# A change to a kernel

A Trainium2 kernel in Tile. Each change is traced through the code before it is run; then its result is given, and at the end why.

## The inputs

From the reference program:

~~~python
D_MODEL = 1024
BATCH = 1
SEQ = 2048
DEPTH = 1
HEAD_DIM = 64
ATT_HEADS = 8
ATT_KV_HEADS = 2
ATT_GROUP = ATT_HEADS // ATT_KV_HEADS
ATT_WIDTH = ATT_HEADS * HEAD_DIM
KV_WIDTH = ATT_KV_HEADS * HEAD_DIM
WINDOW = 128
BLOCK = 128
RWKV_HEADS = 8
RWKV_WIDTH = RWKV_HEADS * HEAD_DIM
DECAY_LORA = 64
AAA_LORA = 64
MV_LORA = 32
GATE_LORA = 128
MIX_WIDTH = ATT_WIDTH + RWKV_WIDTH
ATT_IN = ATT_WIDTH + 2 * KV_WIDTH
RWKV_IN_SIZES = (RWKV_WIDTH, RWKV_WIDTH, RWKV_WIDTH, DECAY_LORA, AAA_LORA, GATE_LORA)
SHIFT_WIDTH = sum(RWKV_IN_SIZES)
IN_WIDTH = ATT_IN + SHIFT_WIDTH
D_FF = 2816
CONV_WIDTH = 3
RMS_EPS = 1e-5
LNX_EPS = 64e-5
NEG_INF = -1e30
kernel_name = "hymba_swa_sink_alibi_rwkv7_convglu"
_first_inputs = setup_inputs
_narrow_inputs = setup_inputs
~~~

The reference program's inputs, by name, type and shape:

~~~text
x: float32 [1, 2048, 1024]
norm1_g: float32 [1, 1024]
w_in: float32 [1, 1024, 2560]
attn_sinks: float32 [1, 8]
shift_mu: float32 [1, 1792]
w0: float32 [1, 512]
w2: float32 [1, 64, 512]
a0: float32 [1, 512]
a2: float32 [1, 64, 512]
g2: float32 [1, 128, 512]
k_k: float32 [1, 512]
k_a: float32 [1, 512]
r_k: float32 [1, 512]
lnx_g: float32 [1, 512]
lnx_b: float32 [1, 512]
v0: float32 [0, 512]
v1: float32 [0, 512, 32]
v2: float32 [0, 32, 512]
w_out: float32 [1, 1024, 1024]
norm2_g: float32 [1, 1024]
ffn_w_gate: float32 [1, 1024, 2816]
ffn_w_up: float32 [1, 1024, 2816]
conv_w: float32 [1, 3, 2816]
conv_b: float32 [1, 2816]
ffn_w_down: float32 [1, 2816, 1024]
final_g: float32 [1024]
~~~

## The kernel

This version passes the check below. Parts that the changes do not touch are left out, as marked.

~~~python
import math
from contextlib import ExitStack
import concourse.bass as bass
import concourse.tile as tile
from concourse import mybir
from concourse.bass import ds
from concourse.masks import make_identity
from concourse._compat import with_exitstack
F32 = mybir.dt.float32
F32R = mybir.dt.float32r
AF = mybir.ActivationFunctionType
ALU = mybir.AluOpType
# ... lines 13 to 15 left out
P = 128
T = 2048
D = 1024
NK = D // P
BLK = 512
NBLK = T // BLK
# ... lines 22 to 24 left out
NPAIR = 4
C = 64
NCH = BLK // C
# ... lines 28 to 42 left out
):
# ... lines 44 to 57 left out
    def act(*args, **kw):
        in_order("act", nc.scalar.activation(*args, **kw))
# ... lines 60 to 64 left out
    tt = ordered("tensor_tensor")
    stt = ordered("scalar_tensor_tensor")
    tsc = ordered("tensor_scalar")
    vcopy = ordered("tensor_copy")
# ... lines 69 to 73 left out
    def f32(ap):
        return ap.bitcast(F32)
# ... lines 76 to 89 left out
    n1g = chan(norm1_g[0], NK, "n1g")
# ... lines 91 to 95 left out
    w_in3 = w_in[0].rearrange("(k p) c -> p k c", p=P)
# ... lines 97 to 100 left out
        act(sq, xt, AF.Square, scale=1.0 / 32.0, accum_out=ms)
# ... lines 102 to 105 left out
    def mm3(ps, passes, first=True, last=True):
# ... lines 107 to 111 left out
    with ExitStack() as A:
        acon = A.enter_context(tc.tile_pool(name="acon", bufs=1))
        hp = A.enter_context(tc.tile_pool(name="hp", bufs=1))
        wp = A.enter_context(tc.tile_pool(name="wp", bufs=2))
        sp = A.enter_context(tc.tile_pool(name="sp", bufs=2))
        tp = A.enter_context(tc.tile_pool(name="tp", bufs=1))
        pp = A.enter_context(tc.tile_pool(name="pp", bufs=2))
        ap_ = A.enter_context(tc.tile_pool(name="attn", bufs=1))
        ps_mm = A.enter_context(tc.tile_pool(name="ps_mm", bufs=2, space=PSUM))
        ps_pre = A.enter_context(tc.tile_pool(name="ps_pre", bufs=2, space=PSUM))
        ps_at = A.enter_context(tc.tile_pool(name="ps_at", bufs=2, space=PSUM))
        ps_ch = A.enter_context(tc.tile_pool(name="ps_ch", bufs=1, space=PSUM))
# ... lines 124 to 127 left out
        def tmp512(name, dt=F32, n=BLK):
            return tp.tile([P, n], dt, tag="t", name=name, bufs=3)
        def fin512(name):
            return tp.tile([P, BLK], F32, tag="f", name=name, bufs=2)
        def pre(name):
            return ps_pre.tile([P, BLK], F32, tag="pre", name=name)
        lwh = acon.tile([P, RW], F32R, name="lwh")
        lwl = acon.tile([P, RW], F32R, name="lwl")
        lgh = acon.tile([P, RW], F32R, name="lgh")
        lgl = acon.tile([P, RW], F32R, name="lgl")
        def lora_weights():
            lw32 = tmp512("lw32")
            nc.scalar.dma_start(out=lw32[0:64], in_=w2[0])
            nc.scalar.dma_start(out=lw32[64:128], in_=a2[0])
            act(lwh, lw32, AF.Copy)
            nc.gpsimd.tensor_tensor(out=lwl, in0=lw32, in1=f32(lwh), op=ALU.subtract)
            lg32 = tmp512("lg32")
            nc.scalar.dma_start(out=lg32, in_=g2[0])
            act(lgh, lg32, AF.Copy)
            nc.gpsimd.tensor_tensor(out=lgl, in0=lg32, in1=f32(lgh), op=ALU.subtract)
        carry = acon.tile([P, 2, 14], F32, name="carry")
        nc.vector.memset(carry, 0.0)
        w0h = achan(w0[0], 4, "w0h")
        a0h = achan(a0[0], 4, "a0h")
        kk_ = achan(k_k[0], 4, "kk_")
        ka_ = achan(k_a[0], 4, "ka_")
        rk_ = achan(r_k[0], 4, "rk_")
        lxg = achan(lnx_g[0], 4, "lxg")
        lxb = achan(lnx_b[0], 4, "lxb")
        sinkb = acon.tile([P, 8], F32, name="sinkb")
        nc.gpsimd.dma_start(out=sinkb, in_=attn_sinks[0:1, :].broadcast_to([P, 8]))
        nkk = acon.tile([P, 4], F32, name="nkk")
        hka = acon.tile([P, 4], F32, name="hka")
        oka = acon.tile([P, 4], F32, name="oka")
# ... lines 162 to 168 stand in the diff
        bias = acon.tile([P, 256], F32, name="bias")
        kTh = acon.tile([P, 5, P], F32R, name="kTh")
        kTl = acon.tile([P, 5, P], F32R, name="kTl")
        vth = acon.tile([P, 5, P], F32R, name="vth")
        vtl = acon.tile([P, 5, P], F32R, name="vtl")
        NE = 3
        Es = [acon.tile([P, NCH, C + 1], F32, name=f"E{i}") for i in range(NE)]
        TTs = [acon.tile([P, NCH, C], F32, name=f"TT{i}") for i in range(2)]
        state = [acon.tile([P, C], F32, name=f"state{j}") for j in range(NPAIR)]
        hs = [slice(0, 64), slice(64, 128)]
        def mixer_consts():
            ts_ = tsc
            ts_(out=w0h, in0=w0h, scalar1=0.5, scalar2=None, op0=ALU.mult)
            ts_(out=a0h, in0=a0h, scalar1=0.5, scalar2=None, op0=ALU.mult)
            ts_(out=nkk, in0=kk_, scalar1=-1.0, scalar2=None, op0=ALU.mult)
            ts_(out=hka, in0=ka_, scalar1=0.5, scalar2=None, op0=ALU.mult)
            ts_(out=oka, in0=ka_, scalar1=-0.5, scalar2=1.0, op0=ALU.mult, op1=ALU.add)
# ... lines 186 to 191 left out
            stt(out=cent, in0=onesb, scalar=-1.0 / HD, in1=ident, op0=ALU.mult, op1=ALU.add)
            nc.vector.memset(rmask, 1.0)
            nc.vector.memset(rmask[:, :, 0:1], 0.0)
            nc.vector.memset(cmask, 1.0)
            for r in (0, 64):
                for s in (0, 1):
                    nc.gpsimd.affine_select(out=cmask[r:r + 64, s, :], in_=cmask[r:r + 64, s, :], pattern=[[1, C]],
# ... lines 199 to 202 left out
            for t_ in TTs:
                nc.gpsimd.memset(t_, 0.0)
            for s_ in state:
                nc.vector.memset(s_, 0.0)
            disti = tmp512("disti", mybir.dt.int32, 256)
            nc.gpsimd.iota(disti, pattern=[[1, 256]], base=-128, channel_multiplier=-1)
            vcopy(out=bias, in_=disti)
            nc.gpsimd.affine_select(out=bias, in_=bias, pattern=[[-1, 256]], compare_op=ALU.is_ge,
                                    fill=NEG * 256.0, base=128, channel_multiplier=1)
            nc.gpsimd.affine_select(out=bias, in_=bias, pattern=[[1, 256]], compare_op=ALU.is_gt,
                                    fill=NEG * 256.0, base=0, channel_multiplier=-1)
            for j in range(4):
                nc.vector.memset(qsc[0:64, j:j + 1], 0.125 * 2.0 ** (j + 1))
# ... lines 216 to 229 stand in the diff
            if not wseq:
                return
            name, srcs = wseq.pop(0)
            w32 = wp.tile([P, NK, P], F32, tag="w32", name=f"w32_{name}", bufs=2)
            o = 0
            for s in srcs:
                n = s.shape[-1]
                nc.sync.dma_start(out=w32[:, :, o:o + n], in_=s)
                o += n
            wstage.append((name, w32))
        def w_split(half):
            if half == 0:
# ... lines 242 to 244 left out
                wready.append((name, wp.tile([P, NK, P], F32R, tag="wh", name=f"wh_{name}"),
                               wp.tile([P, NK, P], F32R, tag="wl", name=f"wl_{name}")))
            elif not wstage:
# ... lines 248 to 251 left out
            act(wh[:, ks], w32[:, ks], AF.Copy)
# ... lines 253 to 258 left out
        def defer(us, fn, key=None):
# ... lines 260 to 269 left out
        H = {}
        U = {}
        def t_in_proj(F, b, name, done):
            box = {}
            def piece(k):
                def go():
                    if k == 0:
                        nm, box["h"], box["l"] = wready.pop(0)
                        assert nm == f"{name}_{b}", (nm, name, b)
                        w_split(0)
                    if k == 2:
                        w_split(1)
                    if k == 0:
                        need(f"h_{b}")
                        box["ps"] = ps_mm.tile([P, BLK], F32, tag="mm", name=f"pin_{name}_{b}")
                    hh, hl = H[b]
                    for kk in (k, k + 1):
                        mm3(box["ps"], [(box["h"][:, kk], box["l"][:, kk], hh[kk], hl[kk])], first=kk == 0, last=kk == NK - 1)
                    if k == NK - 2:
                        done(box["ps"])
                return go
            for k in range(0, NK, 2):
                F.append((1.3, piece(k)))
        def shift_into(b, i, dst, name, then=None):
            def done(ps):
                tmp = tmp512(f"sh_{name}_{b}")
                act(tmp, ps, AF.Copy, scale=omu[:, i:i + 1])
                act(carry[:, b % 2, i:i + 1], ps[:, BLK - 1:BLK], AF.Copy)
                def go():
                    stt(out=dst[:, 1:], in0=ps[:, :BLK - 1], scalar=mu[:, i:i + 1], in1=tmp[:, 1:], op0=ALU.mult, op1=ALU.add)
                    stt(out=dst[:, 0:1], in0=carry[:, (b + 1) % 2, i:i + 1], scalar=mu[:, i:i + 1], in1=tmp[:, 0:1],
                        op0=ALU.mult, op1=ALU.add)
# ... lines 302 to 304 left out
            return done
        def ht_load(i):
            xt = sp.tile([P, D], F32, tag="x", name=f"x_{i}", bufs=2)
            nc.sync.dma_start(out=xt, in_=x_t[i])
            junk = tmp512(f"sq_{i}", mybir.dt.bfloat16, D)
            rs = rms_scale(sp, xt, junk, f"{i}")
            tsc(out=xt, in0=xt, scalar1=rs, scalar2=None, op0=ALU.mult)
            H["x", i] = xt
        def ht_tr(i, q):
            ps = pre(f"pth_{i}_{q}").rearrange("p (k t) -> p k t", k=4)
            for k in range(4):
                tr_(out=ps[:, k], in_=H["x", i][:, (4 * q + k) * P:(4 * q + k + 1) * P], identity=ident)
            is_ = slice(i * P, (i + 1) * P)
            if i < 4:
                hh, hl = H[0]
                for k in range(4):
                    kk = 4 * q + k
                    act(hh[kk][:, is_], ps[:, k], AF.Copy, scale=n1g[:, kk:kk + 1])
                    stt(out=hl[kk][:, is_], in0=ps[:, k], scalar=n1g[:, kk:kk + 1], in1=f32(hh[kk][:, is_]), op0=ALU.mult,
# ... lines 324 to 330 stand in the diff
                    [hp.tile([P, BLK], F32R, tag=f"hl{k}", name=f"hl_{b}_{k}") for k in range(NK)])
        def h_block(b):
            h_tiles(b)
            hh, hl = H[b]
            for k in range(0, NK, 2):
                t_ = sp.tile([P, 2, BLK], F32, tag="x", name=f"hin_{b}_{k}", bufs=2)
                nc.sync.dma_start(out=t_, in_=hTd[:, k:k + 2, b * BLK:(b + 1) * BLK])
                def go(k=k, t_=t_):
                    for i in range(2):
                        act(hh[k + i], t_[:, i], AF.Copy)
                        nc.gpsimd.tensor_tensor(out=hl[k + i], in0=t_[:, i], in1=f32(hh[k + i]), op=ALU.subtract)
                defer(2.5 + 0.7 * k, go, f"h_{b}")
        def t_block(F, b):
            def wa2(ua):
                act(ua[0:64], ua[0:64], AF.Tanh)
                xh = pp.tile([P, BLK], F32R, tag="wah", name=f"wah_{b}", bufs=1)
                xl = pp.tile([P, BLK], F32R, tag="wal", name=f"wal_{b}", bufs=1)
                act(xh, ua, AF.Copy)
                nc.gpsimd.tensor_tensor(out=xl, in0=ua, in1=f32(xh), op=ALU.subtract)
                H[b, "wa"] = (xh, xl)
            def gd2(ug):
                act(ug, ug, AF.Tanh, scale=0.5)
                nc.gpsimd.tensor_scalar(out=ug, in0=ug, scalar1=0.5, scalar2=0.5, op0=ALU.mult, op1=ALU.add)
                def go():
                    gh = pp.tile([P, BLK], F32R, tag="gh", name=f"gh_{b}")
                    gl = pp.tile([P, BLK], F32R, tag="gl", name=f"gl_{b}")
                    act(gh, ug, AF.Copy)
                    nc.gpsimd.tensor_tensor(out=gl, in0=ug, in1=f32(gh), op=ALU.subtract)
                    H[b, "gd"] = (gh, gl)
                defer(1.2, go, f"gd_{b}")
            def wa_done(ps):
                u = tmp512(f"wa_{b}")
                shift_into(b, 12, u, "wa", lambda: wa2(u))(ps)
# ... lines 364 to 376 stand in the diff
                defer(0.8, lambda: tt(out=kl, in0=ps, in1=f32(kh), op=ALU.subtract), f"kv_{b}")
            def av_done(ps):
                vc = tmp512(f"vc_{b}")
# ... lines 380 to 393 stand in the diff
            b, j = divmod(n, NPAIR)
            u = f"{b}_{j}"
            jc = slice(j, j + 1)
            js = slice(j * P, (j + 1) * P)
            S = U[n] = {}
            E = S["E"] = Es[n % NE]
# ... lines 400 to 406 stand in the diff
                need(f"k{j}_{b}")
                need(f"k{j}_{b}")
                ps = pre(f"pss_{u}")
                mm(out=ps[0:2, :], lhsT=ones2, rhs=S["kk2"], start=True, stop=True)
                ssb = tmp512(f"ssb_{u}")[0:2]
                act(ssb, ps[0:2, :], AF.Copy)
                nd = ddpool.tile([2, BLK], F32, tag="nd", name=f"nd_{u}")
                nc.sync.dma_start(out=nd, in_=ssb)
                S["nq"] = tp.tile([P, 8], F32, tag="nq", name=f"nq_{u}")
                nc.sync.dma_start(out=S["nq"], in_=nd.rearrange("h (q t) -> (h q) t", t=8))
            def r_done(ps):
                S["r"] = pp.tile([P, BLK], F32, tag="r", name=f"r_{u}", bufs=1)
                shift_into(b, j, S["r"], f"r{j}")(ps)
            def v_done(ps):
                S["v"] = pp.tile([P, BLK], F32, tag="v", name=f"v_{u}", bufs=1)
                shift_into(b, 8 + j, S["v"], f"v{j}")(ps)
            def norm():
# ... lines 424 to 426 left out
                nd2 = ddpool.tile([2, BLK], F32, tag="nd2", name=f"nd2_{u}")
                nc.sync.dma_start(out=nd2.rearrange("h (q t) -> (h q) t", t=8), in_=nq)
                n2b = S["n2b"] = tp.tile([P, BLK], F32, tag="n2b", name=f"n2b_{u}")
                for hh in range(2):
                    nc.sync.dma_start(out=n2b[hs[hh]], in_=nd2[hh:hh + 1, :].broadcast_to([64, BLK]))
            def pw_():
                need(f"wa_{b}")
                need(f"wa_{b}")
                xh, xl = H[b, "wa"]
                pw = pre(f"pw_{u}")
                mm3(pw, [(lwh[0:64, js], lwl[0:64, js], xh[0:64], xl[0:64])])
                sw = S["En"] = tp.tile([P, BLK], F32, tag="En", name=f"sw_{u}")
                act(sw, pw, AF.Tanh, scale=0.5, bias=w0h[:, jc])
                nc.gpsimd.tensor_scalar(out=sw, in0=sw, scalar1=0.5, scalar2=0.5, op0=ALU.mult, op1=ALU.add)
                def go1():
                    scan(out=sw, data0=rmask.rearrange("p c t -> p (c t)"), data1=sw, initial=0.0, op0=ALU.mult, op1=ALU.add)
                    defer(0.9, go2, f"e_{u}")
                def go2():
                    act(E[:, :, 1:C + 1], v3(sw), AF.Exp, scale=-DECAY)
                    act(sw, sw, AF.Exp, scale=DECAY)
                defer(2.0, go1, f"e_{u}")
            def lora():
# ... lines 449 to 473 stand in the diff
                stt(out=rk, in0=S["r"], scalar=rk_[:, jc], in1=S["kp"], op0=ALU.mult, op1=ALU.mult)
            def ew6():
                kn = S["kn"] = S["n2b"]
                stt(out=kn, in0=S["k"], scalar=nkk[:, jc], in1=S["n2b"], op0=ALU.mult, op1=ALU.mult)
            S["pss"], S["pw"], S["lora"], S["norm"], S["ew"] = pss, pw_, lora, norm, (ew1, ew2, ew3, ew4, ew5, ew6)
            S["done"] = dict(k=k_done, r=r_done, v=v_done)
        def t_x(F, n):
            b, j = divmod(n, NPAIR)
            u = f"{b}_{j}"
            S = U[n]
            T_ = {}
            def writes(i):
                def go():
                    if i == 0:
                        need(f"v{j}_{b}")
                        S["W"] = pp.tile([P, NCH, 2, P], F32, tag="W", name=f"W_{u}")
                        S["XB"] = pp.tile([P, NCH, P], F32, tag="XB", name=f"XB_{u}")
                        S["BKt"] = pp.tile([P, NCH, 2, C], F32, tag="BKt", name=f"BKt_{u}")
                        S["SV"] = pp.tile([P, NCH, 2, C], F32, tag="SV", name=f"SV_{u}")
                        St = state[j]
                        nc.gpsimd.tensor_copy(out=S["SV"][0:64, 0, 0, :], in_=St[0:64])
                        nc.gpsimd.tensor_copy(out=S["SV"][64:128, 0, 1, :], in_=St[64:128])
                    W, E = S["W"], S["E"]
                    s = hs[i % 2]
                    if i < 2:
                        tt(out=W[s, :, i, 0:C], in0=v3(S["kn"])[s], in1=E[s, :, 0:C], op=ALU.mult)
                    else:
                        tt(out=W[s, :, i - 2, C:2 * C], in0=v3(S["r"])[s], in1=E[s, :, 1:C + 1], op=ALU.mult)
                return go
            def pbk(hh):
                def go():
                    BKt, BK = S["BKt"], S["BK"]
                    s, o = hs[hh], hs[1 - hh]
                    pt = v3(pre(f"pbk_{u}_{hh}"))
# ... lines 508 to 520 left out
            def px(q, hh):
                def go():
                    cs = slice(4 * q, 4 * q + 4)
                    s, o = hs[hh], hs[1 - hh]
                    W, XB = S["W"], S["XB"]
                    ps = pre(f"px_{u}_{q}_{hh}").rearrange("p (c t) -> p c t", c=4)
                    for c in range(4):
                        mm(out=ps[:, c], lhsT=S["BK"][s, 4 * q + c, :], rhs=W[s, 4 * q + c, hh, :], start=True, stop=True)
                    tt(out=XB[s, cs, :], in0=ps[0:64], in1=cmb[0:64].broadcast_to([64, 4, P]), op=ALU.mult)
                    act(W[o, cs, hh, :], ps[64:128], AF.Copy)
                    nc.gpsimd.affine_select(out=W[o, cs, hh, :], in_=W[o, cs, hh, :], pattern=[[0, 4], [1, 2], [1, C]],
                                            compare_op=ALU.is_gt, fill=0.0, base=0, channel_multiplier=-1)
                return go
            def inv_in():
                XB = S["XB"]
                dL = ddpool.tile([2, NCH, 2, 32, 32], F32, tag="dL", name=f"dL_{u}")
                for hh in range(2):
                    for d in range(2):
                        r0 = 64 * hh + 32 * d
                        nc.sync.dma_start(out=dL[hh, :, d].rearrange("c i t -> i c t"),
                                          in_=XB[r0:r0 + 32, :, 32 * d:32 * d + 32])
                S["LL"] = tp.tile([P, 32, 32], F32, tag="LL", name=f"LL_{u}")
                S["M"] = tp.tile([P, 8, 32], F32, tag="M", name=f"M_{u}")
                dLf = dL.rearrange("h c d i t -> (h c d) i t")
                nc.sync.dma_start(out=S["LL"], in_=dLf.unsqueeze(0).broadcast_to([4, 32, 32, 32]))
                nc.sync.dma_start(out=S["M"], in_=dLf.rearrange("b (k g) t -> g b k t", g=4))
            def pv():
                SV = S["SV"]
                ps = pre(f"pv_{u}").rearrange("p (q h v) -> p q h v", q=4, h=2)
                for q in range(4):
                    mm(out=ps[:, q].rearrange("p h v -> p (h v)"), lhsT=S["v"][:, q * P:(q + 1) * P], rhs=cent,
                       start=True, stop=True)
                SV4 = SV.rearrange("p (q e) h v -> p q e h v", e=2)
                for e in range(2):
                    for hh in range(2):
                        act(SV4[hs[1 - hh], :, e, hh, :], ps[hs[e], :, hh, :], AF.Copy)
            def subst(i0, i1):
# ... lines 558 to 569 stand in the diff
                Mf = M.rearrange("p k t -> p (k t)")
                for g in range(4):
                    nc.gpsimd.memset(Mf[32 * g:32 * g + 32, g::36], 1.0)
                dT = ddpool.tile([2, NCH, 2, 32, 32], F32, tag="dT", name=f"dT_{u}")
                nc.sync.dma_start(out=dT.rearrange("h c d (k g) t -> g (h c d) k t", g=4), in_=M)
                TT = S["TT"] = TTs[n % 2]
                for hh in range(2):
                    for d in range(2):
                        r0 = 64 * hh + 32 * d
                        nc.sync.dma_start(out=TT[r0:r0 + 32, :, 32 * d:32 * d + 32],
                                          in_=dT[hh, :, d].rearrange("c i t -> i c t"))
            def merge1():
                TT, XB = S["TT"], S["XB"]
                T11 = tp.tile([P, NCH, 32], F32, tag="T11", name=f"T11_{u}")
                vtrans(out=T11, in_=TT[:, :, 0:32])
                ph = pre(f"ph_{u}")[:, 0:256].rearrange("p (c t) -> p c t", c=NCH)
                Hs = S["Hs"] = fin512(f"Hs_{u}")[:, 0:256].rearrange("p (c t) -> p c t", c=NCH)
                for hh in range(2):
                    lo, up = slice(64 * hh, 64 * hh + 32), slice(64 * hh + 32, 64 * hh + 64)
                    for c in range(NCH):
                        mm(out=ph[up, c], lhsT=XB[lo, c, 32:64], rhs=T11[lo, c], start=True, stop=True)
                for hh in range(2):
                    up = slice(64 * hh + 32, 64 * hh + 64)
                    act(Hs[up], ph[up], AF.Copy)
            def merge2():
                TT, Hs = S["TT"], S["Hs"]
                ph = pre(f"ph2_{u}")[:, 0:256].rearrange("p (c t) -> p c t", c=NCH)
                for hh in range(2):
                    lo, up = slice(64 * hh, 64 * hh + 32), slice(64 * hh + 32, 64 * hh + 64)
                    for c in range(NCH):
                        mm(out=ph[lo, c], lhsT=Hs[up, c], rhs=TT[up, c, 32:64], start=True, stop=True)
                for hh in range(2):
                    lo = slice(64 * hh, 64 * hh + 32)
                    act(TT[lo, :, 32:64], ph[lo], AF.Copy)
            return dict(writes=writes, pbk=pbk, pb=pb, px=px, inv_in=inv_in, pv=pv, subst=subst, inv_out=inv_out,
                        merge1=merge1, merge2=merge2)
        def chain(n, fill):
            b, j = divmod(n, NPAIR)
            u = f"{b}_{j}"
            S = U[n]
            W, SV, XB, BKt, TT, E = S["W"], S["SV"], S["XB"], S["BKt"], S["TT"], S["E"]
            St = state[j]
            pY = None
            for c in range(NCH):
                pc = ps_ch.tile([P, 3, C], F32, tag="ch", name=f"pc_{u}_{c}")
                Se = tp.tile([P, C], F32, tag="Se", name=f"Se_{u}_{c}", bufs=2)
                Pt = tp.tile([P, C], F32, tag="Pt", name=f"Pt_{u}_{c}", bufs=2)
                eC = E[:, c, C:C + 1]
                for hh, s in enumerate(hs):
                    mm(out=pc[s, 0], lhsT=W[:, c, hh, 0:C], rhs=SV[:, c, hh, :], start=True, stop=True)
                act(Pt, pc[:, 0], AF.Copy)
                def y1(c=c, pY=pY):
                    for hh, s in enumerate(hs):
                        mm(out=pY[s, c], lhsT=W[:, c, hh, C:2 * C], rhs=SV[:, c, hh, :], start=True, stop=False)
                if c > 0:
                    y1()
                for hh, s in enumerate(hs):
                    act(Se[s], SV[s, c, hh, :], AF.Copy, scale=eC[s])
                fill()
                if c == 0:
                    need("ycopy")
                    pY = ps_ch.tile([P, NCH, C], F32, tag="cy", name=f"pY_{u}")
# ... lines 632 to 639 stand in the diff
                if c < NCH - 1:
                    for hh, s in enumerate(hs):
                        stt(out=SV[s, c + 1, hh, :], in0=pc[s, 2], scalar=eC[s], in1=Se[s], op0=ALU.mult, op1=ALU.add)
                else:
                    stt(out=St, in0=pc[:, 2], scalar=eC, in1=Se, op0=ALU.mult, op1=ALU.add)
                for hh, s in enumerate(hs):
                    mm(out=pY[s, c], lhsT=XB[s, c, C:2 * C], rhs=SV[s, c, hh, :], start=False, stop=True)
                fill()
            Y = S["Y"] = pp.tile([P, NCH, C], F32, tag="Y", name=f"Y_{u}", bufs=1)
            ysq = fin512(f"ysq_{u}")
            def go0():
                act(Y, pY, AF.Copy)
                act(ysq, pY.rearrange("p c v -> p (c v)"), AF.Square, scale=0.125)
                defer(1.0, go1, f"y_{u}")
            var = tp.tile([P, 8], F32, tag="var", name=f"var_{u}")
            def go1():
                vred(out=var, in_=v3(ysq), axis=AX.X, op=ALU.add)
                nc.gpsimd.tensor_scalar(out=var, in0=var, scalar1=LNX_EPS, scalar2=None, op0=ALU.add)
                nc.gpsimd.tensor_tensor(out=var, in0=var, in1=mhalf, op=ALU.pow)
                defer(1.5, go2, f"y_{u}")
            def go2():
                nc.gpsimd.tensor_tensor(out=Y, in0=Y, in1=var.unsqueeze(2).broadcast_to([P, NCH, C]), op=ALU.mult)
            defer(0.1, go0, "ycopy")
        def t_out(n):
            b, j = divmod(n, NPAIR)
            u = f"{b}_{j}"
            S = U[n]
            jc = slice(j, j + 1)
            js = slice(j * P, (j + 1) * P)
            def py(hh):
                def go():
# ... lines 671 to 675 left out
                    yl, s = S["yl"], hs[hh]
                    ps = pre(f"py_{u}_{hh}")
                    for c in range(NCH):
                        tr_(out=ps[0:64, c * C:(c + 1) * C], in_=S["Y"][s, c], identity=ident[s, s])
                    act(yl[s], ps[0:64], AF.Identity, scale=lxg[s, jc], bias=lxb[s, jc])
                    if hh == 1:
                        nc.gpsimd.tensor_tensor(out=yl, in0=yl, in1=S["bv"], op=ALU.add)
                return go
            def pg():
                need(f"yl_{u}")
                need(f"gd_{b}")
                gh, gl = H[b, "gd"]
                ps = pre(f"pg_{u}")
                mm3(ps, [(lgh[:, js], lgl[:, js], gh, gl)])
                yo = fin512(f"yo_{u}")
                tt(out=yo, in0=ps, in1=S["yl"], op=ALU.mult)
                nc.sync.dma_start(out=catT[RW + j * P:RW + (j + 1) * P, b * BLK:(b + 1) * BLK], in_=yo)
# ... lines 693 to 700 stand in the diff
                H[b, j, "q"] = (qh, ql)
            return done
        def t_attn(n):
            b, j = divmod(n, NPAIR)
            S = {}
            def w0_(q2, e):
# ... lines 707 to 712 stand in the diff
                    if q2 == 0 and g == 0:
                        S["o"] = ap_.tile([P, BLK], F32, tag="oT", name=f"oT_{b}_{j}")
                    u = f"{b}_{j}_{q2}_{g}"
                    hd = 4 * g + j
                    gs = hs[g]
                    Pm = S[q2, g] = ap_.tile([P, 2, 256], F32, tag="P", name=f"P_{u}", bufs=2)
                    m = ap_.tile([P, 2], F32, tag="m", name=f"m_{u}", bufs=2)
                    nm = ap_.tile([P, 2], F32, tag="nm", name=f"nm_{u}", bufs=2)
                    es = ap_.tile([P, 2], F32, tag="es", name=f"es_{u}", bufs=2)
                    sm = ap_.tile([P, 2], F32, tag="sm", name=f"sm_{u}", bufs=2)
                    pS = ps_at.tile([P, 2, 256], F32, tag="at", name=f"pS_{u}")
                    for e in range(2):
                        qb = 2 * q2 + e
                        w0 = w0_(q2, e)
                        kks = slice(qb + w0 // P, qb + 2)
                        qs = slice(qb * P, (qb + 1) * P)
                        mm3(pS[:, e, w0:], [(qh[gs, qs], ql[gs, qs], kTh[gs, kks].rearrange("p n t -> p (n t)"),
                                             kTl[gs, kks].rearrange("p n t -> p (n t)"))])
                    for e in range(2):
                        w0 = w0_(q2, e)
                        ttr(out=Pm[:, e, w0:], in0=pS[:, e, w0:], in1=bias[:, w0:],
                                                       scale=2.0 ** -(hd + 1), scalar=sinkb[:, hd:hd + 1], op0=ALU.add,
                                                       op1=ALU.max, accum_out=m[:, e:e + 1])
                    tsc(out=nm, in0=m, scalar1=-1.0, scalar2=None, op0=ALU.mult)
                    tt(out=es, in0=nm, in1=sinkb[:, hd:hd + 1].broadcast_to([P, 2]), op=ALU.add)
                    def go1():
                        act(es, es, AF.Exp)
                        for e in range(2):
                            w0 = w0_(q2, e)
                            act(Pm[:, e, w0:], Pm[:, e, w0:], AF.Exp, bias=nm[:, e:e + 1], accum_out=sm[:, e:e + 1])
                        defer(1.2, go2, f"p_{u}")
                    def go2():
                        tt(out=sm, in0=sm, in1=es, op=ALU.add)
                        recip(out=sm, in_=sm)
                        for e in range(2):
                            w0 = w0_(q2, e)
# ... lines 749 to 751 left out
            def ptr(q2, g):
                def go():
                    u = f"{b}_{j}_{q2}_{g}"
                    e0 = 1 if (b == 0 and q2 == 0) else 0
                    need(f"p_{u}")
                    need(f"p_{u}")
                    Pm = S[q2, g]
                    pT = ps_at.tile([P, 4, P], F32, tag="at", name=f"pT_{u}")
                    for i in range(e0, 4):
                        tr_(out=pT[:, i], in_=Pm[:, i // 2, (i % 2) * P:(i % 2 + 1) * P], identity=ident)
                    th = S["th", g] = ap_.tile([P, 4, P], F32R, tag="pth", name=f"pth_{u}")
                    tl = S["tl", g] = ap_.tile([P, 4, P], F32R, tag="ptl", name=f"ptl_{u}")
                    act(th[:, e0:], pT[:, e0:], AF.Copy)
                    defer(0.6, lambda: tt(out=tl[:, e0:], in0=pT[:, e0:], in1=f32(th[:, e0:]), op=ALU.subtract), f"t_{u}")
                return go
            def pv(q2, g):
# ... lines 768 to 773 stand in the diff
                    pO = ps_at.tile([P, 2, P], F32, tag="at", name=f"pO_{u}")
                    for e in range(2):
                        qb = 2 * q2 + e
                        mm3(pO[0:64, e], [(vth[:, qb + kb, gs], vtl[:, qb + kb, gs], th[:, 2 * e + kb], tl[:, 2 * e + kb])
                                          for kb in range(e0 if e == 0 else 0, 2)])
                    act(S["o"][gs, q2 * 256:(q2 + 1) * 256], pO[0:64].rearrange("p e q -> p (e q)"), AF.Copy)
                    if q2 == 1:
                        r0 = 64 * (4 * g + j)
                        nc.sync.dma_start(out=catT[r0:r0 + 64, b * BLK:(b + 1) * BLK], in_=S["o"][gs])
                return go
            return scores, ptr, pv
# ... lines 785 to 797 stand in the diff
            def at(pos, cost, fn):
                other.append((pos, cost, fn))
            def slot(i, cost, fn):
                at((i + 0.3) / 24, cost, fn)
            if 0 <= xn < NU:
                X = U[xn]["X"] = t_x(None, xn)
                for i, o in ((0, -2), (2, -1), (1, 0), (3, 0)):
                    slot(o, 0.0, X["writes"](i))
                for i, (q, hh) in enumerate(((0, 0), (1, 0), (0, 1), (1, 1))):
                    slot(i, 0.86, X["px"](q, hh))
                slot(3.1, 0.0, X["inv_in"])
                slot(4, 0.43, X["pbk"](0))
                slot(6, 0.43, X["pbk"](1))
                slot(13, 0.86, X["pb"])
                slot(8, 0.86, X["pv"])
                for i in range(1, 31):
                    slot(8.5 + 9 * i / 30, 0.0, X["subst"](i, i + 1))
                slot(17.7, 0.0, X["inv_out"])
                slot(22, 0.4, X["merge1"])
                slot(23, 0.4, X["merge2"])
            if 0 <= on < NU:
                py, pg = t_out(on)
                slot(9, 0.43, py(0))
                slot(10, 0.43, py(1))
# ... lines 822 to 830 stand in the diff
                vtr_next = None
            if PR:
                b, j = divmod(pn, NPAIR)
                if b + 1 < NBLK:
                    i = 4 * (b + 1) + j
                    slot(4, 0.0, lambda i=i: ht_load(i))
                    slot(14, 0.43, lambda i=i: ht_tr(i, 0))
                    slot(16, 0.43, lambda i=i: ht_tr(i, 1))
                if blk:
                    if b == 0:
                        head.append((0.0, lambda: h_tiles(0)))
                        head.append((0.0, lambda: ht_load(0)))
                        for i in range(4):
                            if i < 3:
                                head.append((0.0, lambda i=i: ht_load(i + 1)))
                            if i == 1:
                                head.append((0.0, lora_weights))
                            for q in range(2):
                                head.append((0.45, lambda i=i, q=q: ht_tr(i, q)))
# ... lines 850 to 872 stand in the diff
            hops = 3 * NCH
            dstart = 0.08 if blk and n >= 0 else -1.0
            st = dict(done=0.0, hop=0, turn=0)
            def run_until(lim):
                while True:
                    o = bool(other) and other[0][0] <= lim
                    d = bool(dense) and (st["done"] + 0.5 * dense[0][0] <= total * lim or lim >= 1.0) and lim >= dstart
                    if o and (not d or st["turn"] == 0):
                        _, c, fn = other.pop(0)
                        st["turn"] = 1 if c > 0 else 0
                    elif d:
                        c, fn = dense.pop(0)
# ... lines 885 to 888 left out
                    fn()
                    st["done"] += c
            def fill():
                st["hop"] += 1
                was = st["done"]
                tick(0.25)
                run_until(MS + (1 - MS) * st["hop"] / hops)
                while dense and st["done"] - was < MINQ:
                    c, fn = dense.pop(0)
                    tick(c)
                    fn()
                    st["done"] += c
# ... lines 901 to 942 left out
    with ExitStack() as B:
        bc = B.enter_context(tc.tile_pool(name="bc", bufs=1))
        h2 = B.enter_context(tc.tile_pool(name="h2", bufs=1))
        wp = B.enter_context(tc.tile_pool(name="fwp", bufs=2))
        sp = B.enter_context(tc.tile_pool(name="fsp", bufs=2))
# ... lines 948 to 972 left out
        for hf in range(NHALF):
# ... lines 974 to 976 left out
            for q in range(2):
                xs = []
                for n in range(4):
# ... lines 980 to 983 left out
                    xn = sp.tile([P, D], F32, tag="xn", name=f"xn_{i}", bufs=4)
# ... lines 985 to 1038 left out
                rs = rms_scale(sp, acc[n], sp.tile([P, D], F32, tag="xn", name=f"jo_{i}", bufs=4), f"o{i}")
# ... lines 1040 to 1044 left out
def kernel(**inputs):
# ... lines 1046 to 1052 left out
    for name in _INS:
        a = _np.ascontiguousarray(inputs[name])
        arrays[f"in_{name}_dram"] = a
        args.append(nc.dram_tensor(f"in_{name}_dram", a.shape, _mybir.dt.from_np(a.dtype), kind="ExternalInput").ap())
    for i, (shape, dtype) in enumerate(_OUTS):
        dt = _mybir.dt.from_np(_np.dtype(dtype))
        args.append(nc.dram_tensor(f"out_{i}_dram", shape, dt, kind="ExternalOutput").ap())
# ... lines 1060 to 1064 left out
~~~

## The check

Each version is built for the chip and then run in the instruction-level simulator with its race detector on. The run must end, and the outputs must be finite and agree with the reference within bounds. A version can fail by a data race, a semaphore race, a deadlock, NaN or inf, wrong values, a read of memory that it has not written, or a refusal by the build. The simulator fills memory that was never written with NaN and refuses most reads of bytes that still belong to an earlier tile. Tile gives a tile its slot at its first write; tiles of one tag take their slots in the order in which the code first writes them, while other ready work may be reordered; a deadlock over slots is found when the kernel is built.

## Change 1, to the kernel above

~~~diff
--- before.py
+++ after.py
@@ -162,7 +162,7 @@
         ones2 = acon.tile([P, 2], F32, name="ones2")
         onesb = acon.tile([P, P], F32, name="onesb")
         cent = acon.tile([P, P], F32, name="cent")
-        rmask = acon.tile([P, NCH, C], F32, name="rmask")
+        rmask = acon.tile([P, NCH, C], mybir.dt.bfloat16, name="rmask")
         cmask = acon.tile([P, 2, C], F32, name="cmask")
         cmb = cmask.rearrange("p s t -> p (s t)").unsqueeze(1)
         qsc = acon.tile([P, 4], F32, name="qsc")
@@ -216,14 +216,18 @@
                 nc.vector.memset(qsc[64:128, j:j + 1], 0.125 * 2.0 ** (j + 5))
         def rcols(i):
             return [w_in3[:, :, ATT_IN + i * P:ATT_IN + (i + 1) * P]]
-        wseq = []
-        for b in range(NBLK):
-            wseq += [(f"wa_{b}", rcols(12)), (f"gd_{b}", rcols(13))]
-            for j in range(NPAIR):
-                wseq += [(f"k{j}_{b}", rcols(4 + j)), (f"r{j}_{b}", rcols(j)), (f"v{j}_{b}", rcols(8 + j))]
-                wseq += [(f"q{j}_{b}", [w_in3[:, :, 64 * j:64 * j + 64], w_in3[:, :, 256 + 64 * j:320 + 64 * j]])]
-                if j == 0:
-                    wseq += [(f"ak_{b}", [w_in3[:, :, 512:640]]), (f"av_{b}", [w_in3[:, :, 640:768]])]
+        tiles = [["wa", "k0", "r0", "gd", "v0"], ["k1", "r1", "v1", "ak", "av"], ["q0", "k2", "r2", "v2", "q1"],
+                 ["k3", "r3", "v3", "q2", "q3"]]
+        def wcols(nm):
+            if nm in ("wa", "gd"):
+                return rcols(12 if nm == "wa" else 13)
+            if nm in ("ak", "av"):
+                return [w_in3[:, :, 512:640] if nm == "ak" else w_in3[:, :, 640:768]]
+            j = int(nm[1])
+            if nm[0] == "q":
+                return [w_in3[:, :, 64 * j:64 * j + 64], w_in3[:, :, 256 + 64 * j:320 + 64 * j]]
+            return rcols({"r": 0, "k": 4, "v": 8}[nm[0]] + j)
+        wseq = [(f"{nm}_{b}", wcols(nm)) for b in range(NBLK) for ph in tiles for nm in ph]
         wready = []
         wstage = []
         def w_dma():
@@ -324,7 +328,8 @@
                         op1=ALU.subtract)
             else:
                 ht = tmp512(f"ht_{i}_{q}").rearrange("p (k t) -> p k t", k=4)
-                tt(out=ht, in0=ps, in1=n1g[:, 4 * q:4 * q + 4].unsqueeze(2).broadcast_to([P, 4, P]), op=ALU.mult)
+                for k in range(4):
+                    act(ht[:, k], ps[:, k], AF.Copy, scale=n1g[:, 4 * q + k:4 * q + k + 1])
                 nc.sync.dma_start(out=hTd[:, 4 * q:4 * q + 4, is_], in_=ht)
         def h_tiles(b):
             H[b] = ([hp.tile([P, BLK], F32R, tag=f"hh{k}", name=f"hh_{b}_{k}") for k in range(NK)],
@@ -364,13 +369,13 @@
             def gd_done(ps):
                 u = tmp512(f"gd_{b}")
                 shift_into(b, 13, u, "gd", lambda: gd2(u))(ps)
-            t_in_proj(F, b, "wa", wa_done)
-            t_in_proj(F, b, "gd", gd_done)
+            return {"wa": wa_done, "gd": gd_done}
         def t_kv(F, b):
             def ak_done(ps):
                 if b > 0:
-                    for t_ in (kTh, kTl, vth, vtl):
-                        vcopy(out=t_[:, 0], in_=f32(t_[:, 4]))
+                    for t_ in (kTh, kTl):
+                        nc.gpsimd.tensor_copy(out=t_[:, 0], in_=f32(t_[:, 4]))
+                H["kb"] = b
                 kh = kTh[:, 1:].rearrange("p n t -> p (n t)")
                 kl = kTl[:, 1:].rearrange("p n t -> p (n t)")
                 act(kh, ps, AF.Copy)
@@ -380,14 +385,16 @@
                 act(vc, ps, AF.Copy)
                 H[b, "vc"] = vc
             def vtr():
+                if b > 0:
+                    for t_ in (vth, vtl):
+                        nc.gpsimd.tensor_copy(out=t_[:, 0], in_=f32(t_[:, 4]))
+                H["vb"] = b
                 pt = pre(f"pvt_{b}").rearrange("p (n t) -> p n t", n=4)
                 for n in range(4):
                     tr_(out=pt[:, n], in_=H[b, "vc"][:, n * P:(n + 1) * P], identity=ident)
                 act(vth[:, 1:], pt, AF.Copy)
                 defer(0.8, lambda: tt(out=vtl[:, 1:], in0=pt, in1=f32(vth[:, 1:]), op=ALU.subtract), f"kv_{b}")
-            t_in_proj(F, b, "ak", ak_done)
-            t_in_proj(F, b, "av", av_done)
-            return vtr
+            return {"ak": ak_done, "av": av_done}, vtr
         def v3(ap):
             return ap.rearrange("p (c t) -> p c t", t=C)
         def t_prep(F, n):
@@ -400,7 +407,7 @@
             def k_done(ps):
                 kT = S["k"] = pp.tile([P, BLK], F32, tag="k", name=f"k_{u}", bufs=1)
                 def sq():
-                    kk2 = S["kk2"] = tmp512(f"kk2_{u}")
+                    kk2 = S["kk2"] = tp.tile([P, BLK], F32, tag="n2b", name=f"kk2_{u}")
                     act(kk2, kT, AF.Square, scale=kk_[:, jc])
                 shift_into(b, 4 + j, kT, f"k{j}", sq)(ps)
             def pss():
@@ -449,25 +456,26 @@
                 xh, xl = H[b, "wa"]
                 pa = pre(f"pa_{u}")
                 mm3(pa, [(lwh[64:128, js], lwl[64:128, js], xh[64:128], xl[64:128])])
-                at = S["at"] = tp.tile([P, BLK], F32, tag="at", name=f"at_{u}")
-                act(at, pa, AF.Tanh, scale=0.5, bias=a0h[:, jc])
+                BK = tp.tile([P, NCH, 2, C], F32, tag="BK", name=f"BK_{u}")
+                S["BK"] = BK.rearrange("p c s t -> p c (s t)")
+                S["BK4"] = BK
+                at = S["at"] = BK[:, :, 0]
+                act(at, v3(pa), AF.Tanh, scale=0.5, bias=a0h[:, jc])
                 am = S["kp"] = tp.tile([P, BLK], F32, tag="am", name=f"am_{u}")
-                nc.gpsimd.tensor_scalar(out=am, in0=at, scalar1=hka[:, jc], scalar2=oka[:, jc], op0=ALU.mult, op1=ALU.add)
+                nc.gpsimd.tensor_scalar(out=v3(am), in0=at, scalar1=hka[:, jc], scalar2=oka[:, jc], op0=ALU.mult, op1=ALU.add)
                 nc.gpsimd.tensor_scalar(out=at, in0=at, scalar1=0.5, scalar2=0.5, op0=ALU.mult, op1=ALU.add)
             def ew1():
                 need(f"k{j}_{b}")
                 nc.gpsimd.tensor_tensor(out=S["kp"], in0=S["kp"], in1=S["k"], op=ALU.mult)
             def ew2():
-                stt(out=S["at"], in0=S["k"], scalar=kk_[:, jc], in1=S["at"], op0=ALU.mult, op1=ALU.mult)
+                stt(out=S["at"], in0=v3(S["k"]), scalar=kk_[:, jc], in1=S["at"], op0=ALU.mult, op1=ALU.mult)
             def ew3():
                 need(f"e_{u}")
                 need(f"e_{u}")
-                BK = tp.tile([P, NCH, 2, C], F32, tag="BK", name=f"BK_{u}")
-                S["BK"] = BK.rearrange("p c s t -> p c (s t)")
-                S["BK4"] = BK
+                BK = S["BK4"]
                 nc.gpsimd.tensor_tensor(out=BK[:, :, 1], in0=v3(S["kp"]), in1=v3(S["En"]), op=ALU.mult)
             def ew4():
-                nc.gpsimd.tensor_tensor(out=S["BK4"][:, :, 0], in0=v3(S["at"]), in1=v3(S["En"]), op=ALU.mult)
+                nc.gpsimd.tensor_tensor(out=S["BK4"][:, :, 0], in0=S["at"], in1=v3(S["En"]), op=ALU.mult)
             def ew5():
                 need(f"r{j}_{b}")
                 rk = S["rk"] = S["kp"]
@@ -558,12 +566,13 @@
                 def go():
                     M, LL = S["M"], S["LL"]
                     for i in range(i0, min(i1, 31)):
-                        Mt = tp.tile([P, 8, 32], F32, tag="Mt", name=f"Mt_{u}_{i}")
+                        Mt_ = tp.tile([P, 96], F32, tag="Mt", name=f"Mt_{u}_{i}")
                         m = (i - 1) // 4 + 1
                         w = 31 - i
-                        tt(out=Mt[:, :m, :w], in0=M[:, :m, i:i + 1].broadcast_to([P, m, w]),
+                        Mt = Mt_[:, :m * w].rearrange("p (k t) -> p k t", k=m)
+                        tt(out=Mt, in0=M[:, :m, i:i + 1].broadcast_to([P, m, w]),
                            in1=LL[:, i:i + 1, i + 1:].broadcast_to([P, m, w]), op=ALU.mult)
-                        tt(out=M[:, :m, i + 1:], in0=M[:, :m, i + 1:], in1=Mt[:, :m, :w], op=ALU.add)
+                        tt(out=M[:, :m, i + 1:], in0=M[:, :m, i + 1:], in1=Mt, op=ALU.add)
                 return go
             def inv_out():
                 M = S["M"]
@@ -632,8 +641,8 @@
                     y1(pY=pY)
                 for hh, s in enumerate(hs):
                     mm(out=pc[s, 1], lhsT=TT[s, c, :], rhs=Pt[s], start=True, stop=True)
-                for hh, s in enumerate(hs):
-                    vcopy(out=SV[s, c, hh, :], in_=pc[s, 1])
+                vcopy(out=SV[hs[0], c, 0, :], in_=pc[hs[0], 1])
+                act(SV[hs[1], c, 1, :], pc[hs[1], 1], AF.Copy)
                 fill()
                 for hh, s in enumerate(hs):
                     mm(out=pc[s, 2], lhsT=BKt[:, c, hh, :], rhs=SV[:, c, hh, :], start=True, stop=True)
@@ -693,8 +702,8 @@
             return py, pg
         def q_done(b, j):
             def done(ps):
-                qh = ap_.tile([P, BLK], F32R, tag="qh", name=f"qh{j}_{b}")
-                ql = ap_.tile([P, BLK], F32R, tag="ql", name=f"ql{j}_{b}")
+                qh = ap_.tile([P, BLK], F32R, tag="qh", name=f"qh{j}_{b}", bufs=2)
+                ql = ap_.tile([P, BLK], F32R, tag="ql", name=f"ql{j}_{b}", bufs=2)
                 act(qh, ps, AF.Copy, scale=qsc[:, j:j + 1])
                 defer(0.8, lambda: stt(out=ql, in0=ps, scalar=qsc[:, j:j + 1], in1=f32(qh), op0=ALU.mult, op1=ALU.subtract),
                       f"q{j}_{b}")
@@ -707,6 +716,7 @@
                 return P if (b == 0 and q2 == 0 and e == 0) else 0
             def scores(q2, g):
                 def go():
+                    assert H["kb"] == b
                     need(f"q{j}_{b}")
                     need(f"kv_{b}")
                     qh, ql = H[b, j, "q"]
@@ -768,6 +778,7 @@
                 def go():
                     u = f"{b}_{j}_{q2}_{g}"
                     e0 = 1 if (b == 0 and q2 == 0) else 0
+                    assert H["vb"] == b
                     need(f"t_{u}")
                     th, tl = S["th", g], S["tl", g]
                     gs = hs[g]
@@ -785,13 +796,17 @@
         NU = NBLK * NPAIR
         MS = 0.0
         MINQ = 1.0
+        ATS = [((7, 9, 17, 18), (11, 14, 19, 21), (13, 16, 20.5, 23)),
+               ((5, 7, 15, 17), (9, 12, 18, 21), (11, 14, 20, 23)),
+               ((5, 7, 15, 17), (9, 12, 18, 21), (11, 14, 20, 23)),
+               ((3, 5, 10, 12), (7, 9, 14, 17), (10, 13, 18, 20))]
         vtr_next = None
         w_dma()
         w_dma()
         w_split(0)
         w_split(1)
         for n in range(-2, NU + 1):
-            pn, xn, an, on = n + 2, n + 1, n + 1, n - 1
+            pn, xn, an, on = n + 2, n + 1, n, n - 1
             PR = pn < NU
             blk = PR and pn % NPAIR == 0
             dense, other = [], []
@@ -822,9 +837,10 @@
                 slot(12, 0.65, pg)
             if 0 <= an < NU:
                 sc, pt, pv = t_attn(an)
-                for f, c, ss in ((sc, 0.65, (5, 7, 15, 17)), (pt, 0.43, (9, 12, 18, 21)), (pv, 0.65, (11, 14, 20, 23))):
+                ss = ATS[an % NPAIR]
+                for f, c, sl in zip((sc, pt, pv), (0.65, 0.43, 0.65), ss):
                     for i in range(4):
-                        slot(ss[i], c, f(i // 2, i % 2))
+                        slot(sl[i], c, f(i // 2, i % 2))
             head = []
             if vtr_next is not None:
                 slot(1, 0.43, vtr_next)
@@ -850,23 +866,28 @@
                         head.append((0.0, mixer_consts))
                     else:
                         slot(-1.5, 0.0, lambda: h_block(b))
-                    t_block(head, b)
+                done = {}
+                if j == 0:
+                    done = t_block(None, b)
+                elif j == 1:
+                    done, vtr_next = t_kv(None, b)
                 t_prep(None, pn)
                 S = U[pn]
-                t_in_proj(dense, b, f"k{j}", S["done"]["k"])
-                dense.append((0.65, S["pw"]))
-                t_in_proj(dense, b, f"r{j}", S["done"]["r"])
-                dense.append((0.9, S["pss"]))
-                dense.append((0.65, S["lora"]))
-                t_in_proj(dense, b, f"v{j}", S["done"]["v"])
-                dense.append((0.0, S["norm"]))
-                t_in_proj(dense, b, f"q{j}", q_done(b, j))
+                for nm in tiles[j]:
+                    if nm[0] == "q":
+                        fn = q_done(b, int(nm[1]))
+                    else:
+                        fn = done.get(nm) or S["done"][nm[0]]
+                    t_in_proj(dense, b, nm, fn)
+                    if nm[0] == "k":
+                        dense.append((0.65, S["pw"]))
+                    elif nm[0] == "r":
+                        dense.append((0.9, S["pss"]))
+                        dense.append((0.65, S["lora"]))
                 ews = S["ew"]
                 vi = [i for i, d in enumerate(dense) if d[1] is S["lora"]][0] + 1
-                for i, o in ((5, 8), (4, 6), (3, 5), (2, 4), (1, 2), (0, 1)):
-                    dense.insert(vi + o, (0.0, ews[i]))
-                if blk:
-                    vtr_next = t_kv(dense, b)
+                for fn, o in ((ews[5], 8), (ews[4], 6), (ews[3], 5), (ews[2], 4), (S["norm"], 3), (ews[1], 2), (ews[0], 1)):
+                    dense.insert(min(vi + o, len(dense)), (0.0, fn))
             dense = head + dense
             other.sort(key=lambda t: t[0])
             total = sum(c for c, _ in dense) + sum(c for _, c, _ in other)
~~~

### Trace

1. Hunks in order.
 - `rmask` becomes bf16.
 - `wseq` is rebuilt from `tiles`, so q0..q3, gd, ak and av move to other phases.
 - `ht` is written by four `act` calls instead of one `tt`.
 - `t_block` and `t_kv` return callbacks. The column 0 copies of kTh/kTl and of vth/vtl go to GpSimd, those of vth/vtl inside `vtr`.
 - `kk2` moves from tag "t" to tag "n2b".
 - `BK` is first written in `lora`, and `at` becomes its half 0.
 - `Mt` is a packed view of 96 columns.
 - One half of SV is copied by ScalarE.
 - `qh`/`ql` get two buffers, and asserts check `H["kb"]` and `H["vb"]`.
 - `an = n`, with attention slots taken from `ATS[an % NPAIR]`.
 - The dense list follows `tiles[j]`, and `norm` moves among the ews.

2. `rmask`. Who writes it? `nc.vector.memset(rmask, 1.0)` and the zero column do. Both values are exact in bf16, and VectorE computes in fp32. No fault appears.

3. Weight order. `wseq` runs over b, then `tiles`, and phase j emits `for nm in tiles[j]: t_in_proj(dense, ...)`. Phase 0 of block 0 consumes wa_0, k0_0, r0_0, gd_0, v0_0, which are the first five entries. `assert nm == f"{name}_{b}"` therefore holds. All q tiles of block b are projected in phases 2 and 3 of block b, with `H[b]` still current.

4. `Mt`. The size is m·w with m=(i-1)//4+1 and w=31-i. i=1 gives 30, i=9 gives 66, i=13 gives 72, i=17 gives 70 and i=30 gives 8. The maximum of 72 fits 96.

5. SV split. `vcopy(out=SV[hs[0], c, 0, :], ...)` and `act(SV[hs[1], c, 1, :], ...)` read disjoint quadrants of one PSUM bank. The Trainium skill's PSUM page says different quadrants of a bank may be accessed together, and Tile serializes such pairs anyway. Both engines can read PSUM.

6. `kk2` in tag "n2b", one buffer. The order of first writes is kk2_u, n2b_u, kk2_{u+1}. The last reader of n2b_u (as kn) is `X["writes"](1)` at slot 0 of the next phase. kk2_{u+1} comes only after four pieces of 1.3 of k. The reader stands first in the code, so the slot is freed in time.

7. `BK`, one buffer, first written in `lora`. Its previous tile is read by px (slots 0 to 3) and pbk (slots 4 and 6). In phase 3 dense work before `lora` is 5.2+0.65+5.2+0.9 = 11.95. A phase totals about 28.2 dense plus 16.1 other, 44.3. At hop 7 the limit is 44.3·7/24 = 12.9, while the others already done exceed 3.8, so `lora` cannot have been issued yet. pbk(1), eligible at hop 7, comes first.

8. q buffers. q0 is complete after 5.2 of dense in phase 2, and the first scores stand at slot 7. The limit at hop 7 is about 13 with under 5 of it other work, so `H[b, j, "q"]` exists. q3 reuses q1's slot and is the last dense tile of phase 3, while scores of unit 1 end at slot 17. That closes.

9. kb and vb. Unit (b,3) now runs in phase (b+1,1), where ak of b+1 finishes after 20.8+2.2 = 23 of dense work. Its last scores are at slot 12, eligible at hop 13 with a limit near 24, of which about 10 is other work. So dense stands near 14 and the assert holds. `vtr` of b+1 comes one phase later, after all pv of (b,3).

10. `ATS` against the attention pools. Pool "attn" has `bufs=1`, and `th = S["th", g] = ap_.tile([P, 4, P], F32R, tag="pth", ...)` names no bufs, so all th tiles share one slot, as tl does. Does each pv come before the next ptr?
 - Row 0: ptr 11, pv 13, ptr 14, pv 16, ptr 19, pv 20.5, ptr 21, pv 23. Alternating.
 - Rows 1 and 2: 9, 11, 12, 14, 18, 20, 21, 23 for attention 1, and the same for 2. Alternating, as in the version that passes.
 - Row 3: `((3, 5, 10, 12), (7, 9, 14, 17), (10, 13, 18, 20))` gives ptr0 7, ptr1 9, pv0 10, pv1 13, ptr2 14, ptr3 17, pv2 18, pv3 20. Two ptr stand before the first pv.
 The separate keys `S["th", g]` do not give separate slots, since the tag is the same.

11. Can row 3 still run by waiting? `act(th[:, e0:], pT[:, e0:], AF.Copy)` of ptr1 is the first write of th_1. It needs th_0 released, and th_0 is released by the matmuls of pv0, later in the code. GpSimd and ready work may move ahead, so the question is whether pv0 can go first.

12. pv0 writes pO, tag "at" of ps_at, two slots. First writes of that tag in row 3 are pS0 (3), pS1 (5), pT0 (7), pT1 (9), then at position 10 sc(1,0) and pv(0,0). The `zip` appends sc before pv and the sort is stable, so pS2 comes before pO0. pT0 is free by then, read by the act of th_0 and the tt of tl_0, and pS2 takes its slot. pT1 holds the other until th_1 and tl_1 have been written. pO0 must therefore wait for pS2 or pT1.

13. pT1 cannot free: it waits for th_1, which waits for pv0. pS2 frees when `ttr(out=Pm[:, e, w0:], in0=pS[...])` has read it. Before that in VectorE code stands the deferred `tt(out=tl[:, e0:], in0=pT[:, e0:], in1=f32(th[:, e0:]), ...)` of ptr1. Its delay of 0.6 runs out in hop 11, before sc(1,0), because the fill ticks 0.25 and py(1) costs 0.43. `tt` is `ordered`, and the tt of tl_1 reads th_1. With ttr queued behind it, the cycle is th_1 → release of th_0 → pv0 → slot of pO0 → ttr of pS2 → tt of tl_1 → th_1.

14. A second path points the same way. `act` is kept in order by `in_order("act", ...)`, so the blocked act of th_1 holds all later ScalarE work. The chain's `act(Pt, pc[:, 0], AF.Copy)` of the following hop waits behind it, and the matmul into pc[s,1] needs Pt. If matmuls are also kept in code order, pv0 sits behind those too. The definitions of `ttr` and `mm` are left out, so the strength of each path rests on one unseen order. Either one closes the cycle.

15. First occurrence: n=3 is the first unit with `an % NPAIR` equal to 3, and every fourth unit repeats it. Nothing wrong can be read earlier, since Tile makes the write wait rather than overwrite th_0.

16. Weighing. Steps 2 to 9 close with margins. Steps 10 to 13 leave a one-slot tag whose second tile is first written before the first tile's last reader, with in-order engines and a full two-slot PSUM tag between them. The forecast is a slot deadlock, found at the build. What remains for a pass is that an unordered `ttr` lets pS2 free early.

Verdict before the run: it deadlocks (chance of passing: 8 in 100).

### Result

The version deadlocked.

~~~text
DeadlockException: Deadlock detected!
Tile x_11_5668 (needed by I-5669, InstDMACopy from kernel.py::312) is waiting for a slot of tag 'x' of pool 'sp' (bufs=2); all of that tag's slots are held by x_10_4788, x_9_3933.
Tile SV_1_1_4654 (needed by I-4655, InstTensorCopy from kernel.py::502) is waiting for a slot of tag 'SV' of pool 'pp' (bufs=2); all of that tag's slots are held by SV_0_3_2866, SV_1_0_3788.
Tile w32_q0_1_4320 (needed by I-4321, InstDMACopy from kernel.py::241) is waiting for a slot of tag 'w32' of pool 'wp' (bufs=2); all of that tag's slots are held by w32_ak_1_3835, w32_av_1_4024.
Tile pth_0_3_0_1_4113 (needed by I-4115, InstActivation from kernel.py::59) is waiting for a slot of tag 'pth' of pool 'attn' (bufs=1); all of that tag's slots are held by pth_0_3_0_0_4046.
Tile pO_0_3_0_0_4160 (needed by I-4161, InstMatmult from kernel.py::55) is waiting for a slot of tag 'at' of pool 'ps_at' (bufs=2); all of that tag's slots are held by pS_0_3_1_0_4149, pT_0_3_0_1_4109.
If the tiles on a line above must be live at the same time, raise bufs= for their tag or give some of them another tag.
  line 1081, in kernel: with _tile.TileContext(nc, schedule_with_timeline_sim=True) as tc:
~~~

## Trying a fix

Steps 10 to 13 found it: row 3 of `ATS` puts ptr1 at 9 before pv0 at 10. So pth_0_3_0_1 waits on pth_0_3_0_0, while pO_0_3_0_0 waits on pS_0_3_1_0 and pT_0_3_0_1. The repair must alternate ptr and pv; two buffers would cost SBUF.

~~~diff
--- before.py
+++ after.py
@@ -800,5 +800,5 @@
                ((5, 7, 15, 17), (9, 12, 18, 21), (11, 14, 20, 23)),
                ((5, 7, 15, 17), (9, 12, 18, 21), (11, 14, 20, 23)),
-               ((3, 5, 10, 12), (7, 9, 14, 17), (10, 13, 18, 20))]
+               ((3, 5, 10, 12), (7, 11, 14, 17), (9, 13, 16, 20))]
         vtr_next = None
         w_dma()
~~~

Row 3 now runs ptr 7, pv 9, ptr 11, pv 13, ptr 14, pv 16, ptr 17, pv 20, so each th and tl is read before its successor is written. Scores stay at 3, 5, 10, 12, which keeps the `H["kb"]` assert and the two P buffers in order. The risk is a later fault in the moved `BK`, the q buffers or the column copies, hidden so far; the first three units of attention raised none. Chance of passing: 82 in 100.

The patched version passed the check.

The run confirms that alternating row 3 of `ATS` clears the deadlock and that no second fault stops this version; it was not run on a chip. The patch cures the fault for the check and keeps the change. No other hunk was tested alone.

## Why change 1 failed

A slot must be released before the tag's next tile can be written, and the releasing reader must not itself wait, for a slot or behind other work, on anything that the blocked writer holds up. The rule comes from Tile's slot allocation, with pool `attn` opened at `bufs=1`. Before the change one row served every unit, with ptr and pv at 9, 11, 12, 14, 18, 20, 21, 23, so they alternated.

On a chip. The build stops while the instructions are being ordered, so no program exists and nothing reaches a chip.

The trace in hindsight. The forecast of the trace was right, and steps 10 to 13 decided it.

Step 14 is false where it says "`act(Pt, pc[:, 0], AF.Copy)` of the following hop waits behind it". With three fills per c, ptr(0,1) runs at hop 10, the first fill of c=3, after that `Pt` is written; pv(0,0) follows at hop 11. The chain's ScalarE copy between them is `act(SV[hs[1], c, 1, :], ...)`, and the next `Pt` comes after hop 12, so that path does not close.

Step 1 is false where it says that gd and q3 move to other phases: gd stays in phase 0, now after r0, and q3 stays in phase 3. Nothing later rests on it.

Step 13 rests on left-out definitions of `ttr`, `ordered` and the tick of `defer`; step 7 on left-out lines of `pb`. The failing run settles which tiles hold the slots, not why the `ttr` of pS2 had not released its tile. The patched version passes with sc(1,0) still at 10, since pv(0,0) now stands ahead of it at 9.

To carry over. When slot positions of a software-scheduled pipeline are edited, list for each tag the first writes and last reads in code order, against its number of slots. The safe order has the last read of a slot's tile before the write that reuses the slot. Where that read stands later in the code, check that it can still be issued while the write waits: nothing it needs, a slot of another tag included, may depend on the waiting write.
